# Reordering the opening of the first layer: input turning, forget-gate products, the first query pass, and the forget-row path to the keys

A Trainium2 kernel in raw Bass, reviewed for correctness before it was run.

## The reference

~~~python
import math
import jax, jax.numpy as jnp
from jax import lax
import numpy as np
D_MODEL = 1024
BATCH = 1
SEQ = 512
DEPTH = 2
CHUNK = 64
N_MIXERS = 2
N_A = (DEPTH + 1) // 2
N_B = DEPTH // 2
N_HEADS_A = 16
HEAD_DIM_A = D_MODEL // N_HEADS_A
Q_BLOCK = 128
D_RNN = D_MODEL
N_BLOCKS_B = 8
BLOCK_B = D_RNN // N_BLOCKS_B
CONV_B = 4
LRU_C = 8.0
D_FF = 2816
CONV_F = 3
D_PLE = 256
LN_EPS = 1e-5
ALPHA = (2.0 * DEPTH) ** 0.25
BETA = (8.0 * DEPTH) ** -0.25
kernel_name = "fox_rglru_deepnorm_convffn_hybrid"
def layer_norm(x, g, b):
    xf = x.astype(jnp.float32)
    mu = jnp.mean(xf, axis=-1, keepdims=True)
    xc = xf - mu
    var = jnp.mean(xc * xc, axis=-1, keepdims=True)
    y = xc * lax.rsqrt(var + LN_EPS) * g.astype(jnp.float32) + b.astype(jnp.float32)
    return y.astype(x.dtype)
def causal_dwconv(x, w, b):
    k, c = w.shape
    y = lax.conv_general_dilated(
        x, w[:, None, :].astype(x.dtype), window_strides=(1,), padding=[(k - 1, 0)],
        dimension_numbers=("NWC", "WIO", "NWC"), feature_group_count=c)
    return y + b.astype(x.dtype)
def forgetting_attention(x, w_in, b_f, w_out):
    bsz, s, _ = x.shape
    h, dh = N_HEADS_A, HEAD_DIM_A
    proj = x @ w_in
    q, k, v, fg = jnp.split(proj, [D_MODEL, 2 * D_MODEL, 3 * D_MODEL], axis=-1)
    q = q.reshape(bsz, s, h, dh).transpose(0, 2, 1, 3)
    k = k.reshape(bsz, s, h, dh).transpose(0, 2, 1, 3)
    v = v.reshape(bsz, s, h, dh).transpose(0, 2, 1, 3)
    log_f = jax.nn.log_sigmoid((fg + b_f).astype(jnp.float32))
    c = jnp.cumsum(log_f, axis=1).transpose(0, 2, 1)
    n_blk = s // Q_BLOCK
    qb = q.reshape(bsz, h, n_blk, Q_BLOCK, dh).transpose(2, 0, 1, 3, 4)
    cb = c.reshape(bsz, h, n_blk, Q_BLOCK).transpose(2, 0, 1, 3)
    pos_k = jnp.arange(s)
    scale = 1.0 / math.sqrt(dh)
    def one_block(args):
        q_i, c_i, i = args
        logits = jnp.einsum("bhqd,bhkd->bhqk", q_i, k).astype(jnp.float32) * scale
        logits = logits + c_i[..., None] - c[:, :, None, :]
        pos_q = i * Q_BLOCK + jnp.arange(Q_BLOCK)
        mask = pos_k[None, :] <= pos_q[:, None]
        logits = jnp.where(mask, logits, -jnp.inf)
        probs = jax.nn.softmax(logits, axis=-1)
        return jnp.einsum("bhqk,bhkd->bhqd", probs.astype(v.dtype), v)
    o = lax.map(one_block, (qb, cb, jnp.arange(n_blk)))
    o = o.transpose(1, 0, 3, 2, 4).reshape(bsz, s, D_MODEL)
    return o @ w_out
def rglru_block(x, w_in, conv_w, conv_b, w_a, b_a, w_i, b_i, lam, w_out):
    bsz, s, _ = x.shape
    proj = x @ w_in
    xb, gb = jnp.split(proj, [D_RNN], axis=-1)
    xb = causal_dwconv(xb, conv_w, conv_b)
    xh = xb.reshape(bsz, s, N_BLOCKS_B, BLOCK_B)
    r = jax.nn.sigmoid(jnp.einsum("bsnc,ncd->bsnd", xh, w_a) + b_a).reshape(bsz, s, D_RNN)
    ig = jax.nn.sigmoid(jnp.einsum("bsnc,ncd->bsnd", xh, w_i) + b_i).reshape(bsz, s, D_RNN)
    log_a = -LRU_C * r.astype(jnp.float32) * jax.nn.softplus(-lam.astype(jnp.float32))
    a = jnp.exp(log_a)
    mult = jnp.sqrt(-jnp.expm1(2.0 * log_a))
    u = mult * (ig * xb).astype(jnp.float32)
    def combine(left, right):
        a1, b1 = left
        a2, b2 = right
        return a1 * a2, a2 * b1 + b2
    _, hseq = lax.associative_scan(combine, (a, u), axis=1)
    y = hseq.astype(x.dtype) * jax.nn.gelu(gb)
    return y @ w_out
def conv_ffn(x, w_up, conv_w, conv_b, w_down):
    hdn = x @ w_up
    hdn = causal_dwconv(hdn, conv_w, conv_b)
    val, gate = jnp.split(hdn, [D_FF], axis=-1)
    return (jax.nn.gelu(gate) * val) @ w_down
def setup_inputs(seed: int = 0) -> dict:
    key = jax.random.key(seed)
    ks = jax.random.split(key, 32)
    f32 = jnp.float32
    nrm = lambda k, shape, sc: jax.random.normal(k, shape, f32) * sc
    x = nrm(ks[0], (BATCH, SEQ, D_MODEL), 1.0)
    p = nrm(ks[1], (DEPTH, BATCH, SEQ, D_PLE), 1.0)
    col_scale = jnp.concatenate([
        jnp.ones((2 * D_MODEL,), f32),
        jnp.full((D_MODEL,), BETA, f32),
        jnp.full((N_HEADS_A,), 0.1, f32)])
    a_w_in = nrm(ks[2], (N_A, D_MODEL, 3 * D_MODEL + N_HEADS_A), D_MODEL ** -0.5) * col_scale
    a_b_f = jnp.linspace(1.0, 6.0, N_HEADS_A, dtype=f32)[None, :] + nrm(ks[3], (N_A, N_HEADS_A), 0.1)
    a_w_out = nrm(ks[4], (N_A, D_MODEL, D_MODEL), D_MODEL ** -0.5 * BETA)
    b_w_in = nrm(ks[5], (N_B, D_MODEL, 2 * D_RNN), D_MODEL ** -0.5)
    b_conv_w = nrm(ks[6], (N_B, CONV_B, D_RNN), CONV_B ** -0.5)
    b_conv_b = nrm(ks[7], (N_B, D_RNN), 0.02)
    b_w_a = nrm(ks[8], (N_B, N_BLOCKS_B, BLOCK_B, BLOCK_B), BLOCK_B ** -0.5)
    b_b_a = nrm(ks[9], (N_B, N_BLOCKS_B, BLOCK_B), 0.02)
    b_w_i = nrm(ks[10], (N_B, N_BLOCKS_B, BLOCK_B, BLOCK_B), BLOCK_B ** -0.5)
    b_b_i = nrm(ks[11], (N_B, N_BLOCKS_B, BLOCK_B), 0.02)
    a_pow_c = jax.random.uniform(ks[12], (N_B, D_RNN), f32, 0.9, 0.999)
    a_base = a_pow_c ** (1.0 / LRU_C)
    b_lam = jnp.log(a_base) - jnp.log1p(-a_base)
    b_w_out = nrm(ks[13], (N_B, D_RNN, D_MODEL), D_RNN ** -0.5 * BETA)
    f_w_up = nrm(ks[14], (DEPTH, D_MODEL, 2 * D_FF), D_MODEL ** -0.5)
    f_conv_w = nrm(ks[15], (DEPTH, CONV_F, 2 * D_FF), CONV_F ** -0.5)
    f_conv_b = nrm(ks[16], (DEPTH, 2 * D_FF), 0.02)
    f_w_down = nrm(ks[17], (DEPTH, D_FF, D_MODEL), D_FF ** -0.5 * BETA)
    ln1_g = 1.0 + nrm(ks[18], (DEPTH, D_MODEL), 0.02)
    ln1_b = nrm(ks[19], (DEPTH, D_MODEL), 0.02)
    ln2_g = 1.0 + nrm(ks[20], (DEPTH, D_MODEL), 0.02)
    ln2_b = nrm(ks[21], (DEPTH, D_MODEL), 0.02)
    ple_w = nrm(ks[22], (DEPTH, D_PLE, D_MODEL), D_PLE ** -0.5 * BETA)
    ple_gate_w = nrm(ks[23], (DEPTH, D_MODEL, D_MODEL), D_MODEL ** -0.5)
    ple_gate_b = nrm(ks[24], (DEPTH, D_MODEL), 0.02)
    return {"x": x, "p": p,
            "a_w_in": a_w_in, "a_b_f": a_b_f, "a_w_out": a_w_out,
            "b_w_in": b_w_in, "b_conv_w": b_conv_w, "b_conv_b": b_conv_b,
            "b_w_a": b_w_a, "b_b_a": b_b_a, "b_w_i": b_w_i, "b_b_i": b_b_i,
            "b_lam": b_lam, "b_w_out": b_w_out,
            "f_w_up": f_w_up, "f_conv_w": f_conv_w, "f_conv_b": f_conv_b, "f_w_down": f_w_down,
            "ln1_g": ln1_g, "ln1_b": ln1_b, "ln2_g": ln2_g, "ln2_b": ln2_b,
            "ple_w": ple_w, "ple_gate_w": ple_gate_w, "ple_gate_b": ple_gate_b}
def reference(x, p, a_w_in, a_b_f, a_w_out,
              b_w_in, b_conv_w, b_conv_b, b_w_a, b_b_a, b_w_i, b_b_i, b_lam, b_w_out,
              f_w_up, f_conv_w, f_conv_b, f_w_down,
              ln1_g, ln1_b, ln2_g, ln2_b,
              ple_w, ple_gate_w, ple_gate_b):
    for i in range(DEPTH):
        j = i // N_MIXERS
        if i % N_MIXERS == 0:
            m = forgetting_attention(x, a_w_in[j], a_b_f[j], a_w_out[j])
        else:
            m = rglru_block(x, b_w_in[j], b_conv_w[j], b_conv_b[j], b_w_a[j], b_b_a[j],
                            b_w_i[j], b_b_i[j], b_lam[j], b_w_out[j])
        x = layer_norm(ALPHA * x + m, ln1_g[i], ln1_b[i])
        ff = conv_ffn(x, f_w_up[i], f_conv_w[i], f_conv_b[i], f_w_down[i])
        x = layer_norm(ALPHA * x + ff, ln2_g[i], ln2_b[i])
        gate = jax.nn.sigmoid(x @ ple_gate_w[i] + ple_gate_b[i])
        x = x + gate * (p[i] @ ple_w[i])
    return x
_drawn_inputs = setup_inputs
def setup_inputs(seed=0):
    import zlib
    import numpy as np
    out = dict(_drawn_inputs(seed))
    spreads = {}
    factors = {'b_conv_b': 2.724, 'b_b_a': 64.0, 'b_b_i': 52.981, 'f_conv_b': 6.27, 'ple_gate_b': 8.0}
    for name, (base, spread) in spreads.items():
        noise = np.random.default_rng([zlib.crc32(name.encode()), seed]).standard_normal(out[name].shape)
        drawn = base * np.exp(spread * noise) if base else spread * noise
        out[name] = __import__('jax').numpy.asarray(drawn.astype(out[name].dtype))
    for name, factor in factors.items():
        out[name] = (out[name] * factor).astype(out[name].dtype)
    return out
~~~

## The kernel before

This version passed the check below.

Parts that the change does not touch are left out, as marked.

~~~python
from contextlib import ExitStack
import concourse.bass as bass
from concourse import mybir
F32 = mybir.dt.float32
F32R = mybir.dt.float32r
BF16 = mybir.dt.bfloat16
ALU = mybir.AluOpType
ACT = mybir.ActivationFunctionType
AX_X = mybir.AxisListType.X
P = 128
SEQ = 512
D_MODEL = 1024
DEPTH = 2
HEADS = 16
HEAD_DIM = D_MODEL // HEADS
D_FF = 2816
D_PLE = 256
CONV_F = 3
CONV_B = 4
LN_EPS = 1e-5
ALPHA = (2.0 * DEPTH) ** 0.25
KT = D_MODEL // P
FT = D_FF // P
PAIRS = HEADS // 2
PLE_TILES = D_PLE // P
QT = SEQ // P
UNIT = KT * P
ROW = SEQ * 4
DOWN_LAST = 3
SLOTS = 4
QUAD = 32
PIECES = 4
WARM_UP = 11
TURN_AT = 2
FIRST_AT = (1, 1, 5)
VALUE_BANK = 4
SECOND_AT = (0, 1, 5, 6, 6)
BLOCK_BANK = (2, 3, 4, 7, 1, 2, 3, 4)
GATES_AT = (1, 4)
GATE_BANK = (4, 0, 5, 1)
NEXT_BANK = (2, 3, 6, 7)
LAST_BANK = (1, 2)
TILE_ORDER = [[(0, 0), (0, 1), (1, 0), (1, 1), (2, 0), (3, 0), (2, 1), (3, 1)],
              [(t, half) for t in range(4) for half in range(2)]]
EARLY = 2 * P
MASKED = -3.0e38
LOG1P_TERMS = [1.0 / (2 * n + 1) for n in range(9)]
COLS = {}
def _columns():
    at = 0
    for layer in range(DEPTH):
        for name, n in (("ln1_g", KT), ("ln1_b", KT), ("ln2_g", KT), ("ln2_b", KT), ("gate_b", KT),
                        ("conv", 2 * FT * (CONV_F + 1))):
            COLS[name, layer] = at
            at += n
    for name, n in (("rg_conv", KT * (CONV_B + 1)), ("rg_ba", KT), ("rg_bi", KT), ("rg_lam", KT)):
        COLS[name] = at
        at += n
    return at
N_COLS = _columns()
class Phase:
    def __init__(self, slots, iters, first, filled, split_lead, used_lead, split_first, used_first):
        self.slots, self.iters, self.first, self.filled = slots, iters, first, filled
        self.split_lead, self.used_lead, self.split_first, self.used_first = (
            split_lead, used_lead, split_first, used_first)
    def unit(self, i, r):
        return i * len(self.slots) + (self.first + r)
    def fills(self, i, r):
        stages = [s % SLOTS for s in self.slots]
        s = stages[r]
        return i * stages.count(s) + (self.filled[s] + stages[:r + 1].count(s))
    def stage_free(self, i, r):
        lead = self.split_first if isinstance(i, int) else self.split_lead
        return i * len(self.slots) + (self.first + r + 1 + SLOTS - lead[r])
    def slot_free(self, i, r):
        lead = self.used_first if isinstance(i, int) else self.used_lead
        return i * len(self.slots) + (self.first + r + 1 + SLOTS - lead[r])
    def done(self, i, r):
        return i * len(self.slots) + (self.first + r + 1 + SLOTS)
def plan():
    ring, apart = [3, 0, 1, 2], [7, 4, 5, 6]
    want = [("qkv", [0, 1, 2], PAIRS)]
    for layer in range(DEPTH):
        if layer:
            want += [("rgx", ring * 2, 1), ("rgg", ring * 2, 1)]
        want += [(f"out{layer}", ring + apart, 1), (f"up{layer}", ring, 2 * FT // 4),
                 (f"down{layer}", ring * (FT // 4) + ring[:FT % 4], 1), (f"ple{layer}", ring[FT % 4:], 1),
                 (f"gate{layer}", ring * 2, 1)]
    phases, first, filled = {}, 0, [0] * SLOTS
    last_split, last_used = [-SLOTS] * SLOTS, [-SLOTS] * SLOTS
    for name, slots, iters in want:
        last_used[SLOTS:] = [first - 1] * SLOTS
        split_lead, used_lead, split_first, used_first = [], [], [], []
        before, at = list(filled), first
        for i in range(iters):
            for r, s in enumerate(slots):
# ... lines 97 to 102 left out
                at += 1
        phases[name] = Phase(slots, iters, first, before, split_lead, used_lead, split_first, used_first)
        first = at
    return phases
def hybrid_trunk_kernel(nc, xT, pT, w_square, w_down, w_forget, b_forget, w_lru, columns, outT):
    phases = plan()
    with ExitStack() as ctx:
        def sem(name):
            return ctx.enter_context(nc.semaphore(name))
        start = (nc.sbuf_base + 63) // 64 * 64
        size = 207 * 1024
        ctx.enter_context(nc.sbuf_tensor("arena", [P, size // 4], F32))
# ... lines 115 to 139 left out
        stage = place("stage", [P, SLOTS, UNIT], F32)
        w_hi = place("w_hi", [P, SLOTS, UNIT], F32R)
        w_lo = place("w_lo", [P, SLOTS, UNIT], F32R)
        rows = place("rows", [P, 2, D_MODEL], F32)
# ... lines 144 to 157 left out
        a = [shared]
        in_hi = place("in_hi", [P, KT, SEQ], F32R, a)
        in_lo = place("in_lo", [P, KT, SEQ], F32R, a)
        b = list(a)
# ... lines 162 to 164 left out
        q_a = place("q_a", [P, 2, SEQ], F32R, a)
        k_a = place("k_a", [P, 2, SEQ], F32R, a)
        q_b = place("q_b", [P, 2, SEQ], F32R, a)
        k_b = place("k_b", [P, 2, SEQ], F32R, a)
# ... lines 169 to 175 left out
        up_to = place("up_to", [P, SEQ], F32, a)
        c_rows = place("c_rows", [HEADS, 2, SEQ], F32R, a)
        wf = place("wf", [P, KT, QUAD], F32, a)
        bf = place("bf", [P, 1], F32, a)
# ... lines 180 to 194 left out
        banks = [ctx.enter_context(nc.psum_tensor(f"bank{n}", [P, SEQ], F32)) for n in range(8)]
        rows_dram = nc.dram_tensor("norm_rows", (DEPTH, 32, P), F32, kind="Internal").ap()
        c_dram = nc.dram_tensor("forget_rows", (HEADS, 2, SEQ), F32, kind="Internal").ap()
        unit_loaded = [sem(f"unit_loaded{s}") for s in range(SLOTS)]
        unit_split = sem("unit_split")
        unit_used = sem("unit_used")
        x_loaded = [sem(f"x_loaded{n}") for n in range(KT // 2)]
        fg_w_loaded, fg_b_loaded, cols_loaded = sem("fg_w_loaded"), sem("fg_b_loaded"), sem("cols_loaded")
        fg_padded, pick_set, first_high = sem("fg_padded"), sem("pick_set"), sem("first_high")
        consts_set, warm_set = sem("consts_set"), sem("warm_set")
        x_hi_ready, x_lo_ready = sem("x_hi_ready"), sem("x_lo_ready")
        mix_hi_ready, mix_lo_ready = sem("mix_hi_ready"), sem("mix_lo_ready")
        fg_done, fg_chan, fg_turned, fg_abs, fg_exp, fg_steps, fg_summed, fg_rows = (
            sem(n) for n in ("fg_done", "fg_chan", "fg_turned", "fg_abs", "fg_exp", "fg_steps", "fg_summed",
                             "fg_rows"))
# ... lines 210 to 253 left out
        def _(sp):
            for n in range(3):
                sp.dma_start(x[:, 2 * n:2 * n + 2, :], xT[:, 2 * n:2 * n + 2, :]).then_inc(x_loaded[n], 16)
            sp.wait_ge(x_loaded[3], 16)
            def norm_rows(n):
                if n == 0:
# ... lines 260 to 309 left out
        def _(pool):
# ... lines 311 to 316 left out
            pool.drain()
            pool.memset(q_a[HEAD_DIM:HEAD_DIM + 2, :, :].bitcast(F32), 1.0)
            pool.drain()
            for m in (ident, ident_bf):
# ... lines 321 to 326 left out
            pool.drain()
            pool.sem_inc(consts_set, 1)
            for ph in phases.values():
                for i in rounds(pool, ph):
                    for r, place_at in enumerate(ph.slots):
                        s = place_at % SLOTS
                        high, low = (w_hi, w_lo) if place_at < SLOTS else (far_hi, far_lo)
                        pool.wait_ge(unit_loaded[s], ph.fills(i, r) * 16)
                        pool.wait_ge(unit_used, ph.slot_free(i, r))
# ... lines 336 to 339 left out
                        if ph is phases["qkv"] and isinstance(i, int) and r == 0:
                            whole.then_inc(first_high, 1)
                        pool.drain()
                        for c in range(0, UNIT, UNIT // PIECES):
# ... lines 344 to 348 left out
        def _(pe):
            pe.sem_inc(unit_used, SLOTS)
            def unit_ready(ph, i, r):
                pe.wait_ge(unit_split, ph.done(i, r))
            def three(out, s, c, m_hi, m_lo, first, last):
                pe.matmul(out, w_hi[:, s, c:c + P], m_hi, start=first, stop=False)
                pe.matmul(out, w_hi[:, s, c:c + P], m_lo, start=False, stop=False)
                return pe.matmul(out, w_lo[:, s, c:c + P], m_hi, start=False, stop=last)
            def whole_tile(ph, i, r, bank, hi, lo, beside={}):
                unit_ready(ph, i, r)
# ... lines 359 to 362 left out
                mm.then_inc(unit_used, 1)
            def token_three(out, w_at, c, m_hi, m_lo, first, last):
                high, low = (w_hi, w_lo) if w_at < SLOTS else (far_hi, far_lo)
                wide_hi = high[:, w_at % SLOTS, :].rearrange("p (a b n) -> p a b n", a=4, b=2)[:, :, c, :]
                wide_lo = low[:, w_at % SLOTS, :].rearrange("p (a b n) -> p a b n", a=4, b=2)[:, :, c, :]
                pe.matmul(four(out), m_hi, wide_hi, start=first, stop=False)
                pe.matmul(four(out), m_hi, wide_lo, start=False, stop=False)
                return pe.matmul(four(out), m_lo, wide_hi, start=False, stop=last)
            def turn_tile(n, t, half):
                pe.wait_ge(norm_ready, low_of(n, t, half))
# ... lines 373 to 386 left out
            def turn_forget():
# ... lines 388 to 392 left out
                mm.then_inc(fg_turned, 1)
            def sum_forget():
                pe.wait_ge(fg_steps, 1)
                for t in range(QT):
# ... lines 397 to 401 left out
            S_AT = [(3, 384), (4, 0), (3, 0), (2, 0)]
            def project(j, r, bank, beside={}):
                whole_tile(qkv, j, r, bank, in_hi, in_lo, beside)
            def scores(j, h):
                pe.wait_ge(exp_ready, j * 8 + (h * 4 + 1))
                if h == 0:
                    pe.wait_ge(q_ready, j + 1)
                    pe.wait_ge(k_ready, j + 1)
                    pe.wait_ge(row_loaded, j * 16 + 16)
                def products(t):
                    bank, c = S_AT[t]
                    w = (t + 1) * P
                    if h == 0 and bank == VALUE_BANK:
                        pe.wait_ge(kv_read, j * 2 + 2)
                    pe.matmul(banks[bank][:, c:c + w], q_a[0:HEAD_DIM + 2, h, t * P:(t + 1) * P],
                              k_a[0:HEAD_DIM + 2, h, 0:w], start=True, stop=False, skip_group_check=True)
                    pe.matmul(banks[bank][:, c:c + w], q_b[:, h, t * P:(t + 1) * P], k_b[:, h, 0:w],
                              start=False, stop=False, skip_group_check=True)
                def masked(t):
                    bank, c = S_AT[t]
                    return pe.matmul(banks[bank][:, c + t * P:c + (t + 1) * P], ident_bf[:], mask_bf[:], start=False,
                                     stop=True, skip_group_check=True)
                for t in (3, 2, 1):
# ... lines 425 to 430 left out
            PT_AT = [(5, 0), (6, 0), (5, 0), (5, 256)]
# ... lines 432 to 442 left out
            def sum_values(j, tiles):
                if tiles[0] == 0:
                    pe.wait_ge(vt_read, j + 1)
                for kt in tiles:
                    w, c0 = (QT - kt) * P, sum(QT - t for t in range(kt)) * P
                    pe.wait_ge(pt_read, j * 6 + (3 + min(kt, 2) + 2))
                    for h in range(2):
                        mm = pe.matmul(banks[7][h * HEAD_DIM:(h + 1) * HEAD_DIM, kt * P:SEQ],
                                       v_tok[:, kt, h * HEAD_DIM:(h + 1) * HEAD_DIM], probs_t[:, h, c0:c0 + w],
                                       start=(kt == 0), stop=(kt == QT - 1), skip_group_check=True)
                if tiles[-1] == QT - 1:
                    mm.then_inc(pv_done, 1)
            def turn_values(j):
                pe.wait_ge(kv_read, j * 2 + 2)
                pe.wait_ge(o_read, j + 1)
                for t in range(QT):
                    mm = pe.transpose(banks[7][:, t * P:(t + 1) * P], v_chan[:, t * P:(t + 1) * P], ident[:])
                mm.then_inc(vt_done, 1)
            def head(j, h, at):
                steps = [lambda: turn_probs(j, h, 0), lambda: turn_probs(j, h, 1), lambda: turn_probs(j, h, 2)]
                if h == 1:
                    steps += [lambda: sum_values(j, (0, 1)), lambda: sum_values(j, (2, 3))]
                beside = {}
                for k, step in zip(at, steps):
                    beside.setdefault(k, []).append(step)
                return {k: (lambda todo=todo: [step() for step in todo]) for k, todo in beside.items()}
            def first_block(m):
                if m >= 5:
                    pe.wait_ge(x_tok_ready, m - 4)
                turn_block(m, BLOCK_BANK[m])
            def turn_columns():
                pe.wait_ge(cols_loaded, 16)
                for layer in range(DEPTH):
                    c = COLS["ln1_g", layer]
                    mm = pe.transpose(banks[6][0:32, P + layer * P:2 * P + layer * P], cols[:, c:c + 32], ident[:])
                mm.then_inc(flat_done, 1)
            def first_pass(w, rows, k, first=False, last=False):
                return pe.matmul(banks[0][:], w[:, 0, k * P:(k + 1) * P], rows[:, k, :], start=first, stop=last)
            pe.wait_ge(warm_set, 1)
            for n in range(WARM_UP):
                pe.matmul(banks[7][:], warm[:, 0:P], warm[:], start=True, stop=True)
            pe.wait_ge(fg_padded, 2)
            pe.wait_ge(consts_set, 1)
            for n in range(KT // 2):
                pe.wait_ge(x_loaded[n], 16)
                forget(2 * n)
                forget(2 * n + 1)
                for m in {0: (0, 1), 1: (2, 3), 2: (), 3: (4,)}[n]:
                    first_block(m)
            pe.wait_ge(first_high, 1)
            for k in range(KT):
                pe.wait_ge(x_hi_ready, k + 1)
                first_pass(w_hi, in_hi, k, first=(k == 0))
            turn_forget()
            unit_ready(qkv, 0, 0)
            for k in range(KT):
                first_pass(w_lo, in_hi, k)
            first_block(5)
            first_block(6)
            for k in range(KT):
                pe.wait_ge(x_lo_ready, k + 1)
                mm = first_pass(w_hi, in_lo, k, last=(k == KT - 1))
            mm.then_inc(unit_used, 1)
            first_block(7)
            pe.wait_ge(x_tok_ready, 5)
            project(0, 1, 1)
            sum_forget()
            turn_columns()
            project(0, 2, 5)
            pe.wait_ge(x_tok_ready, KT)
            pe.wait_ge(flat_read, 1)
            with pe.Fori(1, PAIRS) as j:
                scores(j - 1, 0)
                pe.wait_ge(kv_read, j * 2)
                project(j, 0, 0, {TURN_AT: lambda: turn_values(j - 1)})
                scores(j - 1, 1)
                project(j, 1, 1, head(j - 1, 0, FIRST_AT))
                pe.wait_ge(exp_ready, j * 8 + 1)
                project(j, 2, VALUE_BANK, head(j - 1, 1, SECOND_AT))
            def out_step(layer, half, t, k):
                ph = phases[f"out{layer}"]
                r = half * 4 + k // 2
                return token_three(ln_bank(2 * layer, t, half), ph.slots[r], k % 2, mix_hi[:, k, t * P:(t + 1) * P],
                                   mix_lo[:, k, t * P:(t + 1) * P], k == 0, k == KT - 1)
            def early_out(t, beside):
                for k in range(KT - 1):
                    if k % 2 == 0:
                        unit_ready(phases["out0"], 0, k // 2)
                    if t == 0:
                        pe.wait_ge(mix_lo_ready, k + 1)
                    out_step(0, 0, t, k)
                    if k in beside:
                        beside[k]()
            scores(PAIRS - 1, 0)
            pe.wait_ge(kv_read, PAIRS * 2)
            early_out(0, {TURN_AT: lambda: turn_values(PAIRS - 1)})
            scores(PAIRS - 1, 1)
# ... lines 540 to 577 left out
            def square_phase(name, n, at_banks, late_turns, bank_free, early=0):
# ... lines 579 to 581 left out
                def high_step(k, r, at=None):
                    c, s, at = k * P, ph.slots[r] % SLOTS, cols_of(r) if at is None else at
                    if k == 0:
                        unit_ready(ph, 0, r)
                        bank_free(r)
                    pe.matmul(at_banks[r][:, at], w_hi[:, s, c:c + P], x_hi[:, k, at], start=(k == 0), stop=False,
                              skip_group_check=early > 0)
                    pe.matmul(at_banks[r][:, at], w_lo[:, s, c:c + P], x_hi[:, k, at], start=False, stop=False,
                              skip_group_check=early > 0)
                def low_step(k, r, at=None):
                    c, s, at = k * P, ph.slots[r] % SLOTS, cols_of(r) if at is None else at
                    return pe.matmul(at_banks[r][:, at], w_hi[:, s, c:c + P], x_lo[:, k, at], start=False,
                                     stop=(k == KT - 1), skip_group_check=early > 0)
                def finished(mm):
                    mm.then_inc(unit_used, 1)
                if early:
                    first = slice(0, early)
                    pe.wait_ge(ln_lo, low_of(n, 1, 1))
                    for r in range(2):
                        for k in range(KT):
                            if (r, k) == (1, 3):
                                turn_tile(n, 3, 0)
                            high_step(k, r, first)
                            low_step(k, r, first)
                pe.wait_ge(ln_hi, low_of(n, QT - 1, 0))
                for k in range(4):
# ... lines 608 to 771 left out
        def _(dve):
# ... lines 773 to 848 left out
            for m in range(KT):
                dve.wait_ge(x_hi_ready, m + 1)
                dve.tensor_tensor(in_lo[:, m, :], x[:, m, :], in_hi[:, m, :].bitcast(F32),
                                  ALU.subtract).then_inc(x_lo_ready, 1)
                if m == 5:
# ... lines 854 to 872 left out
            dve.tensor_tensor(le, lz, cols[:, c:c + KT], ALU.max).then_inc(lam_abs, 1)
            def queries(j, scored):
                dve.wait_ge(unit_used, phases["qkv"].done(j, 0))
                if scored:
                    dve.wait_ge(s_done, j * 2)
                for h in range(2):
                    dve.tensor_scalar(q_a[0:HEAD_DIM, h, :], banks[0][h * HEAD_DIM:(h + 1) * HEAD_DIM, :],
                                      HEAD_DIM ** -0.5, None, ALU.mult)
                dve.drain()
                for h in range(2):
                    dve.scalar_tensor_tensor(q_b[0:HEAD_DIM, h, :], banks[0][h * HEAD_DIM:(h + 1) * HEAD_DIM, :],
                                             HEAD_DIM ** -0.5, q_a[0:HEAD_DIM, h, :].bitcast(F32), ALU.mult,
                                             ALU.subtract)
                dve.drain()
                dve.sem_inc(q_read, 1)
                dve.tensor_copy(q_b[HEAD_DIM:P, :, :], q_a[0:HEAD_DIM, :, :])
                dve.drain()
                dve.sem_inc(q_ready, 1)
            def keys_low(j):
                dve.wait_ge(kv_read, j * 2 + 1)
                for h in range(2):
                    dve.tensor_tensor(k_b[HEAD_DIM:P, h, :], banks[1][h * HEAD_DIM:(h + 1) * HEAD_DIM, :],
                                      k_a[0:HEAD_DIM, h, :].bitcast(F32), ALU.subtract)
                dve.drain()
                dve.sem_inc(k_ready, 1)
            def maxima(j, h):
                dve.wait_ge(s_done, j * 2 + (h + 1))
                for t, (bank, c) in ((3, (2, 0)), (2, (3, 0)), (0, (3, 384)), (1, (4, 0))):
                    mx = dve.tensor_reduce(stat[:, h, t:t + 1], banks[bank][:, c:c + (t + 1) * P], AX_X, ALU.max,
                                           negate=True)
                    mx.then_inc(max_ready, 1)
            def normalise(j, h):
                dve.wait_ge(exp_ready, j * 8 + (h * 4 + 5))
                dve.reciprocal(stat[:, h, 8:12], stat[:, h, 4:8])
                dve.drain()
                for t in range(QT):
                    a0, w = t * (t + 1) // 2 * P, (t + 1) * P
                    nm = dve.tensor_scalar(probs[:, h, a0:a0 + w], probs[:, h, a0:a0 + w],
                                           stat[:, h, 8 + t:9 + t], None, ALU.mult)
                dve.drain()
                dve.sem_inc(probs_ready, 1)
            def mixed(j):
                dve.wait_ge(mix_hi_ready, j + 1)
                lo = mix_lo[:, bass.ds(j, 1), :].rearrange("p a n -> p (a n)")
                hi = mix_hi[:, bass.ds(j, 1), :].rearrange("p a n -> p (a n)")
                dve.tensor_tensor(lo, banks[7][:], hi.bitcast(F32), ALU.subtract)
                dve.drain()
                dve.sem_inc(mix_lo_ready, 1)
                dve.sem_inc(o_read, 1)
            dve.sem_inc(o_read, 1)
            queries(0, False)
            dve.wait_ge(fg_summed, 1)
            dve.tensor_copy(c_rows[:, 0, :], banks[7][0:HEADS, :])
            dve.drain()
            dve.tensor_tensor(c_rows[:, 1, :], banks[7][0:HEADS, :], c_rows[:, 0, :].bitcast(F32),
                              ALU.subtract).then_inc(fg_rows, 1)
            keys_low(0)
            dve.wait_ge(lam_exp, 1)
            log1p_twice(l0, le, l1, l1, l2)
            dve.tensor_scalar(lz, lz, 0.0, 4.0, ALU.max, ALU.mult)
            dve.drain()
            dve.scalar_tensor_tensor(lam4[:, 5, :], l2, 8.0, lz, ALU.mult, ALU.add)
            dve.drain()
            dve.tensor_scalar(lz, lam4[:, 5, :], -2.0, None, ALU.mult).then_inc(lam_abs, 1)
            with dve.Fori(1, PAIRS) as j:
                maxima(j - 1, 0)
                normalise(j - 1, 0)
                maxima(j - 1, 1)
                normalise(j - 1, 1)
                queries(j, True)
                keys_low(j)
                dve.wait_ge(pv_done, j)
                mixed(j - 1)
            maxima(PAIRS - 1, 0)
            normalise(PAIRS - 1, 0)
            maxima(PAIRS - 1, 1)
            normalise(PAIRS - 1, 1)
            mixed(PAIRS - 1)
            def conv_ffn(layer):
                name = f"up{layer}"
                base = COLS["conv", layer]
                with dve.Fori(0, FT // 2) as i:
                    for half in range(2):
                        for part in (1, 0):
                            r = half * 2 + part
                            c = (i * 4 + r) * (CONV_F + 1) + base
                            t = tmp[:, r, :]
                            dve.wait_ge(conv_first, layer * 2 * FT + i * 4 + (half * 2 + (2 - part)))
                            dve.scalar_tensor_tensor(t[:, 1:SEQ], banks[r][:, 0:SEQ - 1], cols[:, bass.ds(c + 1, 1)],
                                                     t[:, 1:SEQ], ALU.mult, ALU.add)
                            dve.drain()
                            dve.scalar_tensor_tensor(t[:, 2:SEQ], banks[r][:, 0:SEQ - 2], cols[:, bass.ds(c, 1)],
                                                     t[:, 2:SEQ], ALU.mult, ALU.add).then_inc(conv_done, 1)
                            dve.wait_ge(conv_done, layer * 2 * FT + i * 4 + (half * 2 + (2 - part)))
# ... lines 967 to 971 left out
                        dve.wait_ge(h_hi_ready, n)
                        lo = h_lo[:, bass.ds(i * 2 + half, 1), :].rearrange("p a n -> p (a n)")
                        hi = h_hi[:, bass.ds(i * 2 + half, 1), :].rearrange("p a n -> p (a n)")
                        dve.tensor_tensor(lo, tmp[:, half * 2, :], hi.bitcast(F32), ALU.subtract)\
                            .then_inc(h_lo_ready, 1)
# ... lines 977 to 981 left out
            def gate(layer):
# ... lines 983 to 988 left out
                with dve.Fori(0, 2) as i:
                    for r in range(4):
# ... lines 991 to 995 left out
                        dve.tensor_tensor(gate_bank, gate_bank, one(x, m), ALU.add).then_inc(emb_added, 1)
                        dve.wait_ge(x_hi_ready, i * 4 + (KT + r + 1))
                        dve.tensor_tensor(one(in_lo, m), gate_bank, one(in_hi, m).bitcast(F32),
                                          ALU.subtract).then_inc(x_lo_ready, 1)
                        dve.drain()
# ... lines 1001 to 1074 left out
        def _(act):
# ... lines 1076 to 1082 left out
            def channel_rows(n, layer, t, half):
                act.wait_ge(ln_lo, low_of(n, t, half))
                act.copy(block_of(x, t, half), four(ln_bank(n, t, half))).then_inc(x_back, 1)
            def token_block(m, bank):
                act.wait_ge(block_turned, m + 1)
                act.copy(x[:, m % KT, :], banks[bank][:]).then_inc(x_tok_ready, 1)
            act.dma_start(wf_in[:], w_forget).then_inc(fg_w_loaded, 16)
            act.dma_start(stage[:, 0, :], w_square[0]).then_inc(unit_loaded[0], 16)
            act.dma_start(x[:, 6:8, :], xT[:, 6:8, :]).then_inc(x_loaded[3], 16)
            act.wait_ge(fg_padded, 1)
            act.dma_start(bf[0:HEADS, :], b_forget).then_inc(fg_b_loaded, 16)
            act.dma_start(cols[:], columns).then_inc(cols_loaded, 16)
            act.wait_ge(consts_set, 1)
            for g in range(0, P, QUAD):
                picked = act.copy(pick[g:g + QUAD, :], ident[g:g + QUAD, g:g + HEADS])
            picked.then_inc(pick_set, 1)
            for m in range(KT):
                if m % 2 == 0:
                    act.wait_ge(x_loaded[m // 2], 16)
                act.copy(in_hi[:, m, :], x[:, m, :]).then_inc(x_hi_ready, 1)
            def first_block_rows(m):
                act.wait_ge(block_turned, m + 1)
                act.wait_ge(x_lo_ready, m + 1)
                act.copy(x[:, m, :], banks[BLOCK_BANK[m]][:]).then_inc(x_tok_ready, 1)
            for m in range(5):
                first_block_rows(m)
            act.wait_ge(fg_abs, 1)
            act.activation(fg[:, 1, :], fg[:, 1, :], ACT.Exp, scale=-1.0).then_inc(fg_exp, 1)
            for m in range(5, KT):
                first_block_rows(m)
            def key_tiles(j):
                for to in (k_a, k_b):
                    for h in range(2):
                        act.copy(to[0:HEAD_DIM, h, :], banks[1][h * HEAD_DIM:(h + 1) * HEAD_DIM, :])
                act.drain()
                act.sem_inc(kv_read, 1)
            act.wait_ge(unit_used, phases["qkv"].done(0, 1))
            key_tiles(0)
            act.wait_ge(flat_done, 1)
            act.copy(flat[:].rearrange("p a n -> p (a n)"), banks[6][0:32, P:P + DEPTH * P]).then_inc(flat_read, 1)
            act.wait_ge(fg_rows, 1)
            act.dma_start(c_dram, c_rows[:].bitcast(F32)).then_inc(fg_stored, 16)
            act.wait_ge(lam_abs, 1)
            act.activation(lam4[:, 1, :], lam4[:, 1, :], ACT.Exp, scale=-1.0).then_inc(lam_exp, 1)
            act.wait_ge(fg_stored, 16)
            act.wait_ge(cols_loaded, 16)
            def key_rows(j):
                act.dma_start(k_a[HEAD_DIM:HEAD_DIM + 2, :, :].bitcast(F32),
                              c_dram.rearrange("(j h) s n -> j s h n", h=2)[bass.ds(j, 1), :, :, :]
                              .rearrange("a s h n -> (a s) h n")).then_inc(row_loaded, 16)
            def keys(j):
                act.wait_ge(unit_used, phases["qkv"].done(j, 1))
                act.wait_ge(s_done, j * 2)
                key_rows(j)
                key_tiles(j)
            def values(j, turned):
                act.wait_ge(unit_used, phases["qkv"].done(j, 2))
                if turned:
                    act.wait_ge(vt_done, j)
                act.copy(v_chan[:], banks[VALUE_BANK if turned else 5][:]).then_inc(kv_read, 1)
            def token_values(j):
                act.wait_ge(vt_done, j + 1)
                act.copy(v_tok[:].rearrange("p t c -> p (t c)"), banks[7][:]).then_inc(vt_read, 1)
            def exponentials(j, h, weighed):
                if weighed:
                    act.wait_ge(pt_done, j * 6 - (3 - h * 3))
                for n, (t, (bank, c)) in enumerate(((3, (2, 0)), (2, (3, 0)), (0, (3, 384)), (1, (4, 0)))):
                    act.wait_ge(max_ready, j * 8 + (h * 4 + max(n + 1, 3 if n in (1, 2) else 0)))
                    a0, w = t * (t + 1) // 2 * P, (t + 1) * P
                    act.activation(probs[:, h, a0:a0 + w], banks[bank][:, c:c + w], ACT.Exp,
                                   bias=stat[:, h, t:t + 1], accum_out=stat[:, h, 4 + t:5 + t])
                    act.drain()
                    act.sem_inc(exp_ready, 1)
            def turned_probs(j, h, weighed):
                for step, (bank, a0, w) in enumerate(((5, 0, 512), (6, 512, 384), (5, 896, 384))):
                    act.wait_ge(pt_done, j * 6 + (h * 3 + step + 1))
                    if step == 0 and weighed:
                        act.wait_ge(pv_done, j)
                    act.copy(probs_t[:, h, a0:a0 + w], banks[bank][:, 0:w]).then_inc(pt_read, 1)
            def outputs(j):
                act.wait_ge(pv_done, j + 1)
                act.copy(mix_hi[:, bass.ds(j, 1), :].rearrange("p a n -> p (a n)"), banks[7][:])\
                    .then_inc(mix_hi_ready, 1)
            def attend(j, j_next, project_it, first):
                exponentials(j, 0, not first)
                token_values(j)
                exponentials(j, 1, not first)
                turned_probs(j, 0, not first)
                if project_it:
                    keys(j_next)
                turned_probs(j, 1, not first)
                outputs(j)
                if project_it:
                    values(j_next, True)
            act.sem_inc(pt_read, 1)
            act.sem_inc(exp_ready, 1)
            key_rows(0)
            act.wait_ge(flat_read, 1)
            act.dma_start(rows_dram.rearrange("l r n -> r l n"), flat[:]).then_inc(flat_stored, 16)
            values(0, False)
            attend(0, 1, True, True)
            with act.Fori(2, PAIRS) as j:
                attend(j - 1, j, True, False)
            attend(PAIRS - 1, None, False, False)
            def conv_ffn(layer):
                name = f"up{layer}"
                base = COLS["conv", layer]
                with act.Fori(0, FT // 2) as i:
                    for half in range(2):
                        act.wait_ge(unit_used, phases[name].done(i, half * 2 + 1))
                        act.wait_ge(h_lo_ready, i * 2 + (layer * FT + half + 1))
                        for part in (1, 0):
                            r = half * 2 + part
                            c = (i * 4 + r) * (CONV_F + 1) + base
                            act.activation(tmp[:, r, :], banks[r][:], ACT.Identity, bias=cols[:, bass.ds(c + 3, 1)],
                                           scale=cols[:, bass.ds(c + 2, 1)]).then_inc(conv_first, 1)
                        act.wait_ge(conv_done, i * 4 + (layer * 2 * FT + half * 2 + 1))
                        act.activation(tmp[:, half * 2 + 1, :], tmp[:, half * 2 + 1, :],
                                       ACT.Gelu_apprx_tanh).then_inc(gelu_done, 1)
                        act.wait_ge(h_ready, i * 2 + (layer * FT + half + 1))
                        act.copy(h_hi[:, bass.ds(i * 2 + half, 1), :].rearrange("p a n -> p (a n)"),
                                 tmp[:, half * 2, :]).then_inc(h_hi_ready, 1)
            def embedding_input(layer):
                act.wait_ge(unit_used, phases[f"up{layer}"].done(2 * FT // 4 - 1, 3))
                act.wait_ge(h_lo_ready, layer * FT + 2 + FT)
                act.dma_start(p_in[:], pT[layer]).then_inc(p_loaded, 16)
                act.wait_ge(p_loaded, 16 * (layer + 1))
# ... lines 1210 to 1217 left out
            def gate(layer):
                name = f"gate{layer}"
                for m in range(KT):
# ... lines 1221 to 1229 left out
                    if layer < DEPTH - 1:
                        act.wait_ge(emb_added, m + 1)
                        act.copy(in_hi[:, m, :], gate_bank).then_inc(x_hi_ready, 1)
                        act.wait_ge(x_lo_ready, KT + m + 1)
                        act.copy(x[:, m, :], gate_bank).then_inc(tile_read[name], 1)
# ... lines 1235 to 1338 left out
def kernel(**inputs):
# ... lines 1340 to 1379 left out
    ins = [nc.dram_tensor(n, a.shape, F32, kind="ExternalInput").ap() for n, a in arrays.items()]
    out = nc.dram_tensor("outT", (KT, P, SEQ), F32, kind="ExternalOutput").ap()
# ... lines 1382 to 1385 left out
~~~

## The change

The change shortens the start of the kernel. The tensor engine turns the first two input tiles while the forget weights are still being padded, and runs half of the first high-part query pass while the later input tiles are still arriving. The cumulative sum of the forget gates moves inside the first key projection. The vector and scalar engines then handle the forget rows ahead of the first queries and the flat norm rows, so the row DMA into `k_a` starts earlier.

~~~diff
--- before.py
+++ after.py
@@ -30,8 +30,9 @@
 SLOTS = 4
 QUAD = 32
 PIECES = 4
 WARM_UP = 11
+SUM_AT = 5
 TURN_AT = 2
 FIRST_AT = (1, 1, 5)
 VALUE_BANK = 4
 SECOND_AT = (0, 1, 5, 6, 6)
@@ -480,20 +481,28 @@
                 return pe.matmul(banks[0][:], w[:, 0, k * P:(k + 1) * P], rows[:, k, :], start=first, stop=last)
             pe.wait_ge(warm_set, 1)
             for n in range(WARM_UP):
                 pe.matmul(banks[7][:], warm[:, 0:P], warm[:], start=True, stop=True)
+            def high_pass(ks):
+                pe.wait_ge(first_high, 1)
+                for k in ks:
+                    pe.wait_ge(x_hi_ready, k + 1)
+                    first_pass(w_hi, in_hi, k, first=(k == 0))
+            pe.wait_ge(consts_set, 1)
+            pe.wait_ge(x_loaded[0], 16)
+            first_block(0)
+            first_block(1)
             pe.wait_ge(fg_padded, 2)
-            pe.wait_ge(consts_set, 1)
             for n in range(KT // 2):
                 pe.wait_ge(x_loaded[n], 16)
                 forget(2 * n)
                 forget(2 * n + 1)
-                for m in {0: (0, 1), 1: (2, 3), 2: (), 3: (4,)}[n]:
-                    first_block(m)
-            pe.wait_ge(first_high, 1)
-            for k in range(KT):
-                pe.wait_ge(x_hi_ready, k + 1)
-                first_pass(w_hi, in_hi, k, first=(k == 0))
+                if n == 1:
+                    first_block(2)
+                    first_block(3)
+                    high_pass(range(4))
+            first_block(4)
+            high_pass(range(4, KT))
             turn_forget()
             unit_ready(qkv, 0, 0)
             for k in range(KT):
                 first_pass(w_lo, in_hi, k)
@@ -504,10 +513,9 @@
                 mm = first_pass(w_hi, in_lo, k, last=(k == KT - 1))
             mm.then_inc(unit_used, 1)
             first_block(7)
             pe.wait_ge(x_tok_ready, 5)
-            project(0, 1, 1)
-            sum_forget()
+            project(0, 1, 1, {SUM_AT: sum_forget})
             turn_columns()
             project(0, 2, 5)
             pe.wait_ge(x_tok_ready, KT)
             pe.wait_ge(flat_read, 1)
@@ -919,14 +927,14 @@
                 dve.drain()
                 dve.sem_inc(mix_lo_ready, 1)
                 dve.sem_inc(o_read, 1)
             dve.sem_inc(o_read, 1)
-            queries(0, False)
             dve.wait_ge(fg_summed, 1)
             dve.tensor_copy(c_rows[:, 0, :], banks[7][0:HEADS, :])
             dve.drain()
             dve.tensor_tensor(c_rows[:, 1, :], banks[7][0:HEADS, :], c_rows[:, 0, :].bitcast(F32),
                               ALU.subtract).then_inc(fg_rows, 1)
+            queries(0, False)
             keys_low(0)
             dve.wait_ge(lam_exp, 1)
             log1p_twice(l0, le, l1, l1, l2)
             dve.tensor_scalar(lz, lz, 0.0, 4.0, ALU.max, ALU.mult)
@@ -1109,28 +1117,29 @@
             act.wait_ge(fg_abs, 1)
             act.activation(fg[:, 1, :], fg[:, 1, :], ACT.Exp, scale=-1.0).then_inc(fg_exp, 1)
             for m in range(5, KT):
                 first_block_rows(m)
+            def key_rows(j):
+                act.dma_start(k_a[HEAD_DIM:HEAD_DIM + 2, :, :].bitcast(F32),
+                              c_dram.rearrange("(j h) s n -> j s h n", h=2)[bass.ds(j, 1), :, :, :]
+                              .rearrange("a s h n -> (a s) h n")).then_inc(row_loaded, 16)
             def key_tiles(j):
                 for to in (k_a, k_b):
                     for h in range(2):
                         act.copy(to[0:HEAD_DIM, h, :], banks[1][h * HEAD_DIM:(h + 1) * HEAD_DIM, :])
                 act.drain()
                 act.sem_inc(kv_read, 1)
+            act.wait_ge(fg_rows, 1)
+            act.dma_start(c_dram, c_rows[:].bitcast(F32)).then_inc(fg_stored, 16)
             act.wait_ge(unit_used, phases["qkv"].done(0, 1))
             key_tiles(0)
+            act.wait_ge(fg_stored, 16)
+            key_rows(0)
             act.wait_ge(flat_done, 1)
             act.copy(flat[:].rearrange("p a n -> p (a n)"), banks[6][0:32, P:P + DEPTH * P]).then_inc(flat_read, 1)
-            act.wait_ge(fg_rows, 1)
-            act.dma_start(c_dram, c_rows[:].bitcast(F32)).then_inc(fg_stored, 16)
             act.wait_ge(lam_abs, 1)
             act.activation(lam4[:, 1, :], lam4[:, 1, :], ACT.Exp, scale=-1.0).then_inc(lam_exp, 1)
-            act.wait_ge(fg_stored, 16)
             act.wait_ge(cols_loaded, 16)
-            def key_rows(j):
-                act.dma_start(k_a[HEAD_DIM:HEAD_DIM + 2, :, :].bitcast(F32),
-                              c_dram.rearrange("(j h) s n -> j s h n", h=2)[bass.ds(j, 1), :, :, :]
-                              .rearrange("a s h n -> (a s) h n")).then_inc(row_loaded, 16)
             def keys(j):
                 act.wait_ge(unit_used, phases["qkv"].done(j, 1))
                 act.wait_ge(s_done, j * 2)
                 key_rows(j)
@@ -1175,9 +1184,8 @@
                 if project_it:
                     values(j_next, True)
             act.sem_inc(pt_read, 1)
             act.sem_inc(exp_ready, 1)
-            key_rows(0)
             act.wait_ge(flat_read, 1)
             act.dma_start(rows_dram.rearrange("l r n -> r l n"), flat[:]).then_inc(flat_stored, 16)
             values(0, False)
             attend(0, 1, True, True)
~~~

## The check

The check is the build for the chip, then a run in the instruction-level simulator with its race detector on. The run must end, and the outputs must be finite and agree with the reference within bounds. The ways it can end:

A. it passes
B. a data race: two accesses to the same memory (SBUF, PSUM or DRAM) that nothing orders, a PSUM bank conflict among them
C. a semaphore race: a wait that different increments can meet, or an increment or clear that is not ordered with a wait and can change what the wait sees
D. deadlock or hang: instructions wait on each other for ever, whether the build finds the cycle, the simulator stops, or the run times out
E. NaN or inf turns up in an output or on the way
F. wrong values: finite, but they differ from the reference by more than the check allows
G. a read of memory that was never written or still holds another tile's data, or an access out of bounds
H. the build refuses the kernel: no space, an operand or instruction that the hardware rules do not allow, or a check of the builder such as low-precision accumulation
I. the chip stops the program with an error

## The review, before the run

**`x[:, 0, :]` and `x[:, 1, :]`: the riskiest place.** Three engines use these tiles.
- PE reads them in `first_block(0)` and `first_block(1)`, and again in `forget(0)` and `forget(1)`. `forget` runs on `x_loaded` alone with the F32 weights `wf`, so it reads `x` and not `in_hi`.
- DVE reads them for `in_lo`.
- ACT overwrites them in place: `act.copy(x[:, m, :], banks[BLOCK_BANK[m]][:])`.

ACT's guards are `act.wait_ge(block_turned, m + 1)` and `act.wait_ge(x_lo_ready, m + 1)`. In the old order every `forget(m)` stood before `first_block(m)` on PE. Matmuls complete in program order (the Trainium skill, "TensorE: Matmul & The Clock Gate"), so `block_turned >= m + 1` also covered the forget read.

In the new order blocks 0 and 1 come first, then `pe.wait_ge(fg_padded, 2)`, then `forget(0)` and `forget(1)`. `block_turned` reaches 1 and 2 with both forget reads still ahead, so that wait no longer covers them.

The other guard is `x_lo_ready >= 1`. It comes from DVE after `x_hi_ready >= 1`, which comes from ACT itself. It covers `forget(0)` only if DVE waits for `fg_done` before its `in_lo` loop, and those lines are not shown.
- ACT's visible code contains no forget copy and Pool cannot read PSUM, so the `fg_done` to `fg_chan` copy is on DVE.
- The hook `if m == 5:` in the `in_lo` loop is its natural home, because tiles 6 and 7 and the last forget products arrive at that point.
- In that case `x_lo_ready` 1 to 6 do not depend on `forget`, and the ACT writes of tiles 0 and 1 are unordered with PE's reads.

By timing ACT is late, since it makes eight `in_hi` copies first, so the values would probably be right. A race detector goes by ordering, not timing.

**Blocks 2 to 7.** Blocks 2 and 3 follow `forget(2)` and `forget(3)`. Block 4 follows all eight. Blocks 5 to 7 keep their place and their `x_tok_ready` waits. Safe.

**Bank 0.** The high pass is split 4 + 4. `first=(k == 0)` starts the bank once. Between the halves PE issues `forget(4..7)` and block 4 (bank 1). The old order implies `forget` accumulates in bank 5 or 6: blocks used 1, 2, 3, 4 and 7 during it, and bank 0 was started right after it with no visible wait for a reader. Safe.

**Bank 7.** `sum_forget` now runs at k = 5 of `project(0, 1, 1)`, after `pe.wait_ge(x_tok_ready, 5)`, so ACT has read block 3. The open group in bank 1 is separate. The next writer is `turn_values(0)`, which waits for `kv_read >= 2`. ACT gives that increment only after `fg_rows`, which follows DVE's last read of bank 7. Safe.

**Deadlock.**
- The chain is `turn_forget`, `fg_abs`, `fg_exp`, `fg_steps`, `sum_forget`, `fg_summed`, `fg_rows`, the ACT store, `key_tiles(0)`, `keys_low(0)`.
- ACT issues the exponential before it waits for `fg_rows`.
- `project(0, 1)` needs nothing from `queries(0)`.
- `first_high` and `x_hi_ready` 1 to 4 need nothing from the later PE code.
- No cycle found.

**`k_a` and `c_dram`.** `key_rows(0)` follows `fg_stored >= 16` and writes partitions 64–65, while `key_tiles` writes 0–63. `row_loaded` still gets 16 per pair. The first scores wait for `j * 16 + 16` with j = 0. Safe.

**Queries.** Bank 0 is now read later. `project(1, 0, 0)` follows `scores(0, 0)`, which waits for `q_ready >= 1`. Safe.

**Counts and numerics.** `unit_used`, `kv_read`, `fg_stored` and `block_turned` get the same number of increments from the same engines. The high terms keep their order. No shape or dtype changes.

**Least trust:** `first_block(0)` and `first_block(1)` ahead of `forget(0)` and `forget(1)`.

Chances: A 0.33, B 0.59, C 0.01, D 0.03, E 0.01, F 0.01, G 0.01, H 0.01, I 0.00.

Forecast: B

## The result

The version failed with a data race.

~~~text
RaceCondition: Single-core race (core 0)
WRITE(x_54) without proper synchronization with prior op READ(x_54) which is PE instruction #20, but this WRITE is only synchronized with PE instructions through #15.
Prior Instruction I-1557 :  PE Matmult wait:S[x_loaded0]>=16 out=[dt.float32@bank5_set:[[512, 32], [1, 512]]] in=[dt.float32@x_54_set:[[4096, 128], [1, 512]], dt.float32@wf_88_set:[[256, 128], [1, 32]]] start_tensor_calc=True stop_tensor_calc=False tile_size=(128, 32) tile_position=(0, 0) 
Current Instruction I-6649 : ACT TensorCopy wait:S[x_lo_ready]>=1 out=[dt.float32@x_54_set:[[4096, 128], [1, 512]]] in=[dt.float32@bank2_set:[[512, 128], [1, 512]]]  update:S[x_tok_ready]++1
~~~

## The repair

A later version passed the same check. Against the failing version:

~~~diff
--- before.py
+++ after.py
@@ -1103,19 +1103,19 @@
             act.wait_ge(consts_set, 1)
             for g in range(0, P, QUAD):
                 picked = act.copy(pick[g:g + QUAD, :], ident[g:g + QUAD, g:g + HEADS])
             picked.then_inc(pick_set, 1)
             for m in range(KT):
                 if m % 2 == 0:
                     act.wait_ge(x_loaded[m // 2], 16)
                 act.copy(in_hi[:, m, :], x[:, m, :]).then_inc(x_hi_ready, 1)
             def first_block_rows(m):
-                act.wait_ge(block_turned, m + 1)
+                act.wait_ge(block_turned, max(m + 1, 3))
                 act.wait_ge(x_lo_ready, m + 1)
                 act.copy(x[:, m, :], banks[BLOCK_BANK[m]][:]).then_inc(x_tok_ready, 1)
             for m in range(5):
                 first_block_rows(m)
             act.wait_ge(fg_abs, 1)
             act.activation(fg[:, 1, :], fg[:, 1, :], ACT.Exp, scale=-1.0).then_inc(fg_exp, 1)
             for m in range(5, KT):
                 first_block_rows(m)
             def key_rows(j):
~~~

## Why

**The two accesses.** The tool names a PE matmul that reads `x` with `wf` into `bank5`, with `start_tensor_calc=True`. The operands and the start flag make it the first forget-gate product, in `forget(0)`, which reads `x[:, 0, :]`. The write is an ACT copy from `bank2` that raises `x_tok_ready`. `BLOCK_BANK[0]` is 2 and the copy's wait is `x_lo_ready >= 1`, so it is `first_block_rows(0)`, which writes `x[:, 0, :]` in place.

**What ordered them before.** Inside the loop over `n`, PE issued `forget(2 * n)` and `forget(2 * n + 1)` and then the blocks. Every `forget(m)` therefore preceded `first_block(m)`. `act.wait_ge(block_turned, m + 1)` asks only for the block's transposes. PE matmuls finish in program order, so the wait also covered the earlier forget read. That protection was implied by code order and had no wait of its own.

**What the change did.** It moved two blocks to the front:

`first_block(0)`
`first_block(1)`
`pe.wait_ge(fg_padded, 2)`

The loop that issues `forget(0)` and `forget(1)` comes after them. `block_turned` can now reach 1 and 2 before either forget read has been issued. ACT's waits on `block_turned` did not change, so their thresholds kept a meaning that PE no longer gave them.

**The tool's numbers.** The write is ordered with PE only through #15, and the read is #20. `WARM_UP` is 11. If `turn_block`, which is left out, issues four transposes per block, block 0 ends at 11 + 4 = 15 and block 1 ends at 19. `forget(0)` is then #20. The numbers fit exactly, but the four is inferred, and so is that the count leaves out waits and semaphore increments.

**The other wait.** `act.wait_ge(x_lo_ready, m + 1)` depends on DVE, whose first `in_lo` subtraction needs only `x_hi_ready` in the lines shown. The report settles that nothing on this path orders ACT behind #20. It does not show where DVE waits for `fg_done`.

**Tile 1.** `first_block_rows(1)` waited for `block_turned >= 2`, and `forget(1)` stands after `first_block(1)`. By the code order shown it has the same fault. The report stops at the first race, so a second one was not shown.

**The repair.** One line does it: `act.wait_ge(block_turned, max(m + 1, 3))`. The third increment belongs to block 2, which PE turns in the `n == 1` trip after `forget(0)` to `forget(3)`. For m = 0 and m = 1 the threshold rises from 1 and 2 to 3, and both forget reads are then covered. For m = 2 and above the value is unchanged.

This is a cure. The write now waits on a PE instruction that stands behind the reads in an in-order stream. It adds no cycle, since the repaired version ran to its end: in the lines shown, before `first_block(2)` PE needs the input loads, `consts_set`, `fg_padded` and the warm-up. `first_block` waits on `x_tok_ready` only for m of 5 or more.

**Lines with no part in it.** The split `high_pass`, `SUM_AT`, the later `queries(0, False)` and the moved `key_rows(0)` all remain in the repaired version, and it passed. The hunk lines around the changed wait are only context.

**Not settled.** No run shows whether ACT ever overtakes the forget read in time, or whether any value came out wrong.

## On a chip

It could do harm: the engines run in parallel and are ordered only by semaphores (the Trainium skill, "Trainium Architecture — The Big Picture"), so an early ACT copy would feed turned data to `forget(0)` and spoil the forget gates without an error. In the code ACT first makes eight `in_hi` copies, which makes the overtaking unlikely but does not rule it out. No chip run is shown.

## The review in hindsight

The review was right in the letter, the place and the mechanism. The deciding step was to ask what `block_turned >= m + 1` had covered besides the transposes: "so that wait no longer covers them". It then tested the second guard instead of accepting it, and saw that `x_lo_ready` helps only if DVE waits for `fg_done` first.

That last point rested on lines left out. The review marked it as a condition and took the `if m == 5:` hook as the likely place. The report confirms only that no such ordering stands before the first `in_lo` subtraction; it does not confirm the hook.

Its reading that `forget` accumulates in "bank 5 or 6" also agrees with the report's `bank5`. The areas it closed as safe, among them the bank 0 split, bank 7, `k_a` and the counts, stayed unchanged in the version that passed. No real flaw is visible.

## What to carry to other kernels

When instructions are reordered on one engine, list every wait on other engines whose semaphore that engine raises, and ask which earlier reads each threshold covered only through program order. For a buffer overwritten in place, check that the writer is ordered behind every reader, not just the reader that carries the increment. If one reader moves behind the increment, check whether the threshold can be raised to an increment that follows that reader, as the repair does with `max(m + 1, 3)`, whether that engine completes those instructions in order, and whether the later wait closes a cycle. A long stretch of other work before the write is not an ordering.
